# A change to a kernel

A Trainium2 kernel in raw Bass. Each change is traced through the code before it is run; then its result is given, and at the end why.

## The inputs

From the reference program:

~~~python
D_MODEL = 2048
BATCH = 1
SEQ = 512
DEPTH = 2
N_MIXERS = 2
N_A_LAYERS = (DEPTH + 1) // 2
N_B_LAYERS = DEPTH // 2
EPS = 1e-6
EXPAND = 2
CHUNK = 128
A_WIDTH = EXPAND * D_MODEL
A_GROUPS = 16
A_GROUP_DIM = A_WIDTH // A_GROUPS
B_HEAD_DIM = 128
B_HEADS = D_MODEL // B_HEAD_DIM
B_WIDTH = B_HEADS * B_HEAD_DIM
Q_BLOCK = 128
FORGET_BIAS_MEAN = 3.0
kernel_name = "hybrid_gmlp_fox_interleaved"
_drawn_inputs = setup_inputs
def setup_inputs(seed: int = 0) -> dict:
    key = jax.random.key(seed)
    ks = jax.random.split(key, 13)
    f32 = jnp.float32
    x = jax.random.normal(ks[0], (BATCH, SEQ, D_MODEL), f32)
    a_norm_g = 1.0 + 0.05 * jax.random.normal(ks[1], (N_A_LAYERS, D_MODEL), f32)
    a_w_in = jax.random.normal(ks[2], (N_A_LAYERS, D_MODEL, 3 * A_WIDTH), f32) * D_MODEL ** -0.5
    a_v_norm_g = 1.0 + 0.05 * jax.random.normal(ks[3], (N_A_LAYERS, A_WIDTH), f32)
    a_w_s = jax.random.normal(ks[4], (N_A_LAYERS, A_GROUPS, CHUNK, CHUNK), f32) * CHUNK ** -0.5
    a_b_s = 1.0 + 0.1 * jax.random.normal(ks[5], (N_A_LAYERS, A_GROUPS, CHUNK), f32)
    a_w_out = jax.random.normal(ks[6], (N_A_LAYERS, A_WIDTH, D_MODEL), f32) * A_WIDTH ** -0.5
    b_norm_g = 1.0 + 0.05 * jax.random.normal(ks[7], (N_B_LAYERS, D_MODEL), f32)
    b_w_in = jax.random.normal(ks[8], (N_B_LAYERS, D_MODEL, 4 * B_WIDTH + B_HEADS), f32) * D_MODEL ** -0.5
    b_f_bias = FORGET_BIAS_MEAN + 0.5 * jax.random.normal(ks[9], (N_B_LAYERS, B_HEADS), f32)
    b_q_norm_g = 1.0 + 0.05 * jax.random.normal(ks[10], (N_B_LAYERS, B_HEAD_DIM), f32)
    b_k_norm_g = 1.0 + 0.05 * jax.random.normal(ks[11], (N_B_LAYERS, B_HEAD_DIM), f32)
    b_w_out = jax.random.normal(ks[12], (N_B_LAYERS, B_WIDTH, D_MODEL), f32) * B_WIDTH ** -0.5
    return {"x": x, "a_norm_g": a_norm_g, "a_w_in": a_w_in, "a_v_norm_g": a_v_norm_g,
            "a_w_s": a_w_s, "a_b_s": a_b_s, "a_w_out": a_w_out,
            "b_norm_g": b_norm_g, "b_w_in": b_w_in, "b_f_bias": b_f_bias,
            "b_q_norm_g": b_q_norm_g, "b_k_norm_g": b_k_norm_g, "b_w_out": b_w_out}
def setup_inputs(seed=0):
    import zlib
    import numpy as np
    out = dict(_drawn_inputs(seed))
    spreads = {}
    factors = {'a_v_norm_g': 4.413, 'b_norm_g': 3.763, 'b_q_norm_g': 7.548, 'b_k_norm_g': 8.0}
    for name, (base, spread) in spreads.items():
        noise = np.random.default_rng([zlib.crc32(name.encode()), seed]).standard_normal(out[name].shape)
        drawn = base * np.exp(spread * noise) if base else spread * noise
        out[name] = __import__('jax').numpy.asarray(drawn.astype(out[name].dtype))
    for name, factor in factors.items():
        out[name] = (out[name] * factor).astype(out[name].dtype)
    return out
~~~

## The kernel

This version passes the check below. Parts that the changes do not touch are left out, as marked.

~~~python
from contextlib import ExitStack
import concourse.bass as bass
from concourse import mybir
F32 = mybir.dt.float32
F32R = mybir.dt.float32r
BF16 = mybir.dt.bfloat16
ACT = mybir.ActivationFunctionType
ALU = mybir.AluOpType
AX = mybir.AxisListType
ds = bass.ds
P = 128
EPS = 1e-6
def build_trunk(nc, x, a_norm_g, a_w_in, a_v_norm_g, a_w_s, a_b_s, a_w_out,
                b_norm_g, b_w_in, b_f_bias, b_q_norm_g, b_k_norm_g, b_w_out, out):
    SEQ, D = x.shape[1], x.shape[2]
    NT = SEQ // P
    KC = D // P
    AW = a_w_out.shape[1]
    G = a_w_s.shape[1]
    GD = AW // G
    H = b_f_bias.shape[1]
    HD = b_q_norm_g.shape[1]
    FB = 512
    NF = D // FB
    VB = AW // FB
    R = 4
    LEAD = R - 1
    X1 = FB // P
    OK = GD // P
    assert (NT, NF, GD, HD, OK, SEQ) == (4, 4, 256, P, 2, 512) and G == H == 16 == KC
    OT = NF * OK
    SCALE = float(HD) ** -0.5
    NEG = -1e30
    A0 = VB * KC
    AL = A0 + KC
    APAIR = 2 * (KC + OT)
    AE = AL + (G // 2 - 1) * APAIR
    B0 = AE + KC + 2 * OT
    BL = B0 + KC
    BPAIR = 2 * KC + OT
# ... lines 41 to 45 left out
    assert LAST == NF * 4
    assert A0 % R == AL % R == APAIR % R == AE % R == B0 % R == BPAIR % R == 0
# ... lines 48 to 51 left out
    a_out = a_w_out[0]
# ... lines 53 to 55 left out
    cum_dram = nc.dram_tensor("cum_rows", [H, SEQ], F32).ap()
    with ExitStack() as ctx:
        def sb(name, shape, dt=F32):
            return ctx.enter_context(nc.sbuf_tensor(name, shape, dt))
        def sem(name):
            return ctx.enter_context(nc.semaphore(name))
        acc = sb("acc", [P, NT, D])
        xh = sb("xh", [P, KC, SEQ], F32R)
        xl = sb("xl", [P, KC, SEQ], F32R)
        v_all = sb("v_all", [P, G * NT * GD])
# ... lines 66 to 73 stand in the diff
        ident = sb("ident", [P, P])
        ident_b = sb("ident_b", [P, P], BF16)
# ... lines 76 to 85 stand in the diff
        rstd = sb("rstd", [P, NT])
        hrstd = sb("hrstd", [P, NT])
        vsq = sb("vsq", [P, NT, VB])
        vms = sb("vms", [P, 2, NT])
        vrstd = sb("vrstd", [P, NT])
        qkss = sb("qkss", [P, NT, 2])
        qkms = sb("qkms", [P, NT, 2])
        qkr = sb("qkr", [P, NT, 2])
        nmax = sb("nmax", [P, NT])
# ... lines 95 to 101 stand in the diff
            at[0] += n
            return ap.rearrange(pattern, **sizes) if pattern else ap
        qk = part(NT * 2 * HD, "p (t s d) -> p t s d", t=NT, s=2)
        vn = part(NT * HD, "p (t d) -> p t d", t=NT)
        zb = part(NT * HD, "p (t d) -> p t d", t=NT)
        yb = part(NT * HD, "p (t d) -> p t d", t=NT)
        qT = part(SEQ)
        kT = part(SEQ)
# ... lines 110 to 112 left out
        cum_row = part(2 * SEQ, "p (b s) -> p b s", b=2)
# ... lines 114 to 117 left out
        rstd_row, f_lin, f_abs, f_min, f_log, f_one, cum_T = (part(SEQ)[0:H, :] for _ in range(7))
# ... lines 119 to 121 left out
        assert at[0] <= G * NT * GD
        y_last, y_last_lo = xh[:, KC - OK:, :], xl[:, KC - OK:, :]
        wf_hi, wf_lo = yh[:, 0, 0:KC * H], yl[:, 0, 0:KC * H]
        ps = [ctx.enter_context(nc.psum_tensor(f"ps{i}", [P, 4, 512], F32)) for i in range(2)]
        w_loaded = [sem(f"w_loaded{s}") for s in range(R)]
        hi_ready = sem("hi_ready")
        lo_ready = sem("lo_ready")
# ... lines 129 to 138 stand in the diff
        ssx_ready = sem("ssx_ready")
        msx_ready = sem("msx_ready")
        rstd_ready = sem("rstd_ready")
        hrstd_ready = sem("hrstd_ready")
        v_out = sem("v_out")
        vsq_ready = sem("vsq_ready")
# ... lines 145 to 151 stand in the diff
        ws_T_ready = sem("ws_T_ready")
# ... lines 153 to 159 stand in the diff
        y_ready = sem("y_ready")
        yT_psum = sem("yT_psum")
        yh_ready = sem("yh_ready")
        yl_ready = sem("yl_ready")
        sum_out = sem("sum_out")
# ... lines 165 to 205 left out
        def _(sp):
            def load(n, i, src, first=False):
                s = i % R
                if not first:
                    sp.wait_ge(lo_ready, n + (i - R + 1))
# ... lines 211 to 213 left out
                sp.dma_start(dst, src).then_inc(w_loaded[s], 16)
# ... lines 215 to 217 left out
            def a_block(n, off, g):
                for k in range(KC):
                    load(n, off + k, a_uz[k * P:(k + 1) * P, :, ds(g * GD, GD)])
# ... lines 221 to 239 left out
            with sp.Fori(0, G // 2 - 1) as j:
# ... lines 241 to 244 left out
                out_proj(n, 2 * KC + OT, a_out, j * (2 * GD) + GD)
            a_block(AE, 0, G - 1)
            out_proj(AE, KC, a_out, (G - 2) * GD)
            out_proj(AE, KC + OT, a_out, (G - 1) * GD)
# ... lines 249 to 257 left out
            for f, S, heads in LAST_BLOCKS:
                for h in heads:
                    load(BE, i, b_out[h * HD:(h + 1) * HD, f * FB:(f + 1) * FB])
                    i += 1
            for f in range(NF - 1):
                sp.wait_ge(bank_added, (NF + f + 1) * NT)
                sp.dma_start(out_t[:, :, f * FB:(f + 1) * FB],
                             acc[:, :, f * FB:(f + 1) * FB]).then_inc(out_stored, 16)
            for t in range(NT):
                sp.wait_ge(bank_added, (2 * NF - 1) * NT + t + 1)
                sp.dma_start(out_t[:, t, D - FB:D], acc[:, t, D - FB:D]).then_inc(out_stored, 16)
            sp.wait_ge(out_stored, 16 * (NF - 1 + NT))
        @block.gpsimd
        def _(pool):
            pool.memset(ident[:, :], 0.0).then_inc(const_ready, 1)
# ... lines 273 to 276 left out
            for m in (ident, ident_b):
# ... lines 278 to 281 left out
            def power(dst, src, n):
                return pool.tensor_tensor(dst, src, mhalf[:, 0:n], ALU.pow)
            pool.wait_ge(msx_ready, 1)
            power(rstd[:, :], msx[:, :], NT).then_inc(rstd_ready, 1)
# ... lines 286 to 296 stand in the diff
                pool.affine_select(out=ws_raw[:, s, :], in_=ws_raw[:, s, :], compare_op=ALU.is_ge,
                                   fill=0.0, base=0, pattern=[[-1, P]], channel_multiplier=1)\
# ... lines 299 to 312 stand in the diff
            pool.dma_start(fb_col[0:H, :], b_f_bias.rearrange("a h -> h a")).then_inc(gains_loaded, 16)
            pool.dma_start(wf_raw.rearrange("p (k h) -> p k h", h=H), b_f).then_inc(wf_loaded, 16)
            pool.memset(f_one, 1.0).then_inc(const_ready, 1)
            pool.wait_ge(msx_ready, 2)
            pool.wait_ge(hrstd_ready, 1)
            power(rstd[:, :], msx[:, :], NT).then_inc(rstd_ready, 1)
# ... lines 319 to 321 left out
            def load_cum(h, s, first=False):
                if not first:
                    pool.wait_ge(logits, (h - 1) * NT)
                pool.dma_start(cum_row[:, s, :], cum_dram[ds(h, 1), :].broadcast_to([P, SEQ]))\
# ... lines 326 to 329 left out
            load_cum(0, 0, first=True)
            load_cum(1, 1, first=True)
# ... lines 332 to 334 left out
                for s in range(2):
                    load_cum(j * 2 + s, s)
                    head_power(j * 2 + s)
        @block.scalar
# ... lines 339 to 346 stand in the diff
                s = i % R
                act.wait_ge(w_loaded[s], q * 16 + (i // R * 16 + 16))
                if not first:
                    act.wait_ge(tile_used, n + (i - R + 1))
                act.activation(w_hi[:, s, :], w_raw[:, s, :], ACT.Copy).then_inc(hi_ready, 1)
            def step(n, q, i):
                split(n, q, i + LEAD)
            def x_high(k, gain, done, S=1):
                act.wait_ge(xT_ready, done + k + 1)
                act.activation(xh[:, k, :], ps[S][:, k % 4, :], ACT.Copy,
                               scale=gain[:, k:k + 1]).then_inc(xh_ready, 1)
            def x_square(t, done):
# ... lines 359 to 365 stand in the diff
            split(0, 0, 2, first=True)
            for k in (2, 3):
                x_high(k, a_gain, 0)
            for k in range(KC):
                split(0, 0, k + LEAD, first=k + LEAD < R)
                if 4 <= k + 3 < KC:
                    x_high(k + 3, a_gain, 0)
# ... lines 373 to 377 left out
            def v_leave(n, i, S, b):
                act.wait_ge(tile_used, n + i)
                for t in range(NT):
                    act.activation(v[:, ds(b * 2, 2), t, :], ps[S][:, t, :].rearrange("p (g d) -> p g d", g=2),
                                   ACT.Gelu_apprx_tanh, scale=rstd[:, t:t + 1]).then_inc(v_out, 1)
# ... lines 383 to 389 stand in the diff
            for k in range(KC):
                step(KC, KC // R, k)
            v_leave(KC, KC, 1, 1)
            with act.Fori(1, VB // 2) as j:
                for e in range(2):
                    n, q = j * (2 * KC), j * (2 * KC // R)
# ... lines 396 to 431 stand in the diff
                out_steps(n, q, KC)
# ... lines 433 to 440 stand in the diff
                if k + 4 < KC:
                    x_high(k + 4, b_gain, KC)
                if k in (3, 5, 7, 9):
                    x_square((k - 3) // 2, NT)
                elif k == 10:
                    act.wait_ge(wf_loaded, 16)
                    act.activation(wf_hi, wf_raw, ACT.Copy).then_inc(wf_hi_ready, 1)
                elif k == 13:
# ... lines 449 to 451 left out
                    act.activation(f_abs, f_abs, ACT.Exp, scale=-1.0).then_inc(f_act, 1)
                    act.wait_ge(f_act, 2)
                    act.activation(f_abs, f_abs, ACT.Ln, bias=1.0).then_inc(f_act, 1)
            def head_leave(n, i, h, S):
                act.wait_ge(tile_used, n + i)
                act.wait_ge(yb_ready, h)
                for t in range(NT):
                    ins = act.activation(zb[:, t, :], ps[S][:, t, 3 * HD:4 * HD], ACT.Tanh,
                                         scale=hrstd[:, t:t + 1])
                ins.then_inc(tanh_b, 1)
                for t in range(NT):
                    ins = act.activation(vn[:, t, :], ps[S][:, t, 2 * HD:3 * HD], ACT.Copy,
                                         scale=rstd[:, t:t + 1])
                ins.then_inc(v_b, 1)
            def head_squares(h):
                act.wait_ge(qk_out, h + 1)
                act.wait_ge(probsT_psum, h)
                for t in range(NT):
                    for s in range(2):
                        ins = act.activation(probs[:, (2 * t + s) * P:(2 * t + s + 1) * P], qk[:, t, s, :],
                                             ACT.Square, scale=rstd[:, t:t + 1],
                                             accum_out=qkss[:, t, s:s + 1])
                ins.then_inc(qkss_ready, 1)
            def q_turned(h, O):
                act.wait_ge(qkT_psum, h * 2 + 1)
                act.activation(qT, ps[O][:, 0, :], ACT.Copy).then_inc(qT_ready, 1)
# ... lines 478 to 482 left out
                        .then_inc(probs_ready, 1)
            def probs_turned(h, O):
                act.wait_ge(probsT_psum, h + 1)
# ... lines 486 to 492 stand in the diff
                    step(n, q, off + k)
                    if k == 1:
                        head_squares(h - 1)
# ... lines 496 to 501 left out
                    elif k == 12:
                        y_turned(h - 1, 1 - S, hi)
                head_leave(n, off + KC, h, S)
            act.wait_ge(rstd_ready, 2)
            act.wait_ge(hrstd_ready, 2)
            head_leave(B0, KC, 0, 0)
            with act.Fori(0, H // 2 - 2) as j:
                n, q = j * BPAIR + BL, j * (BPAIR // R) + BL // R
                b_block(n, q, 0, j * 2 + 1, 1, yh[:, 0, :])
                b_block(n, q, KC, j * 2 + 2, 0, yh[:, 1, :])
                for i in range(OT):
                    step(n, q, 2 * KC + i)
            q = BE // R
            b_block(BE, q, 0, H - 3, 1, yh[:, 0, :])
            b_block(BE, q, KC, H - 2, 0, yh[:, 1, :])
            b_block(BE, q, 2 * KC, H - 1, 1, xh[:, 0, :])
            for i in range(LAST - LEAD):
# ... lines 519 to 527 left out
                elif i == 9:
                    y_turned(H - 1, 0, xh[:, 1, :])
        @block.tensor
        def _(pe):
            def tile(n, i, S, hi, lo, start, stop):
                s = i % R
                pe.wait_ge(lo_ready, n + (i + 1))
                for t in range(NT):
                    a, b = hi[:, t * P:(t + 1) * P], lo[:, t * P:(t + 1) * P]
                    pe.matmul(ps[S][:, t, :], a, w_hi[:, s, :], start=start, stop=False)
                    pe.matmul(ps[S][:, t, :], a, w_lo[:, s, :], start=False, stop=False)
                    mm = pe.matmul(ps[S][:, t, :], b, w_hi[:, s, :], start=False, stop=stop)
# ... lines 540 to 545 stand in the diff
                for t in range(NT):
                    mm = pe.transpose(ps[S][:, k % 4, t * P:(t + 1) * P],
                                      acc[:, t, k * P:(k + 1) * P], ident[:, :])
                mm.then_inc(xT_ready, 1)
            pe.wait_ge(const_ready, 7)
            pe.wait_ge(a_rows_loaded, 16)
            pe.transpose(ps[0][:, 0, 0:KC], a_rows[:, :], ident[0:KC, 0:KC]).then_inc(rows_T, 1)
# ... lines 553 to 561 stand in the diff
                for c in (2, 3) if k == 0 else (k + 3,):
                    if c < KC:
                        if c < X1:
# ... lines 565 to 568 left out
            for k in range(KC):
                in_tile(KC, k, k, 1)
            with pe.Fori(1, VB // 2) as j:
                for S in range(2):
                    pe.wait_ge(v_out, j * (2 * NT) + (S * NT - NT))
                    for k in range(KC):
                        in_tile(j * (2 * KC), S * KC + k, k, S)
# ... lines 576 to 607 stand in the diff
                for f in range(NF):
                    for gate in gates[f]:
                        pe.wait_ge(*gate)
                    for k in range(OK):
                        tile(n, off + f * OK + k, sets[f], hi[:, k, :], lo[:, k, :], k == 0, k == OK - 1)
                        if f * OK + k in inside:
                            inside[f * OK + k]()
            def a_out(n, off, g, S, count, leaves, inside={}, hi=yh, lo=yl):
                out_proj(n, off, [1 - S, S, 1 - S, S], hi, lo,
                         [[(yl_ready, count)],
                          [leaves],
                          [(sum_out, g * NF + 1)],
                          [(sum_out, g * NF + 2)]],
# ... lines 621 to 630 stand in the diff
                n = j * APAIR + AL
                for e in range(2):
                    g, S, off = j * 2 + (e + 1), 1 - e, e * (KC + OT)
                    a_block(n, off, g, S)
                    pe.wait_ge(mix_ready, g + 1)
                    a_out(n, off + KC, g, S, g, (block_out, g + 1))
# ... lines 637 to 650 stand in the diff
                pe.wait_ge(xl_ready, KC + max(k + 1, 4))
                in_tile(B0, k, k, 0)
                if k == 0:
                    pe.wait_ge(sum_out, S0)
                if k + 4 < KC:
                    turn_x(k + 4, KC)
                if k == 12:
                    pe.wait_ge(xl_ready, 2 * KC)
                    pe.wait_ge(rstd_ready, 2)
                    for t in range(NT):
                        mm = pe.transpose(ps[1][0:H, 1, t * P:(t + 1) * P],
                                          rstd[:, t:t + 1].broadcast_to([P, H]), ident[:, :])
                    mm.then_inc(rstdT_psum, 1)
                    pe.wait_ge(wf_lo_ready, 1)
                    for c in range(KC):
                        f_hi, f_lo = wf_hi[:, c * H:(c + 1) * H], wf_lo[:, c * H:(c + 1) * H]
                        o = ps[1][0:H, 0, :]
                        pe.matmul(o, f_hi, xh[:, c, :], start=(c == 0), stop=False)
                        pe.matmul(o, f_hi, xl[:, c, :], start=False, stop=False)
                        mm = pe.matmul(o, f_lo, xh[:, c, :], start=False, stop=(c == KC - 1))
                    mm.then_inc(f_psum, 1)
            pe.wait_ge(cumT_ready, 1)
            for t in range(NT):
                mm = pe.transpose(ps[1][:, 2, t * H:(t + 1) * H], cum_T[:, t * P:(t + 1) * P],
                                  ident[0:H, 0:H])
            mm.then_inc(cumc_psum, 1)
            def turn_qk(h, O):
                pe.wait_ge(heads_out, h + 1)
                pe.wait_ge(qk_normed, h + 1)
                for s in range(2):
                    for t in range(NT):
                        mm = pe.transpose(ps[O][:, s, t * P:(t + 1) * P], qk[:, t, s, :], ident[:, :])
                    mm.then_inc(qkT_psum, 1)
# ... lines 684 to 691 left out
            def turn_probs(h, O):
                pe.wait_ge(probs_ready, h * NT + NT)
                for b in range(NB):
                    mm = pe.transpose(ps[O][:, b // 4, b % 4 * P:(b % 4 + 1) * P],
                                      probs[:, b * P:(b + 1) * P], ident[:, :])
                mm.then_inc(probsT_psum, 1)
            def attend(h, O):
                pe.wait_ge(probsT_act, h + 1)
                pe.wait_ge(probsT_dve, h + 1)
                for i in range(NT):
                    for c in range(i + 1):
                        b = row_at[i] + c * P
                        mm = pe.matmul(ps[O][:, 3, i * P:(i + 1) * P], probs_T[:, b:b + P],
                                       vn[:, c, :], start=(c == 0), stop=(c == i))
                mm.then_inc(attended, 1)
            def turn_yb(h, O):
                pe.wait_ge(yb_ready, h + 1)
                for t in range(NT):
                    mm = pe.transpose(ps[O][:, 0, t * P:(t + 1) * P], yb[:, t, :], ident[:, :])
                mm.then_inc(yT_psum, 1)
            def b_block(n, off, h, S, added=None):
                for k in range(KC):
                    in_tile(n, off + k, k, S)
                    if k == 3 and added is not None:
                        pe.wait_ge(sum_out, added)
# ... lines 717 to 727 left out
            with pe.Fori(0, H // 2 - 2) as j:
                n = j * BPAIR + BL
                pe.wait_ge(sum_out, j * NF + (S0 - 1))
                b_block(n, 0, j * 2 + 1, 1, added=j * NF + S0)
                pe.wait_ge(yl_ready, j * 2 + (G + 1))
# ... lines 733 to 739 left out
            pe.wait_ge(sum_out, S1 - 1)
            b_block(BE, 0, H - 3, 1, added=S1)
            pe.wait_ge(yl_ready, G + H - 3)
            b_block(BE, KC, H - 2, 0)
            pe.wait_ge(yl_ready, G + H - 2)
# ... lines 745 to 747 left out
            for b, (f, S, heads) in enumerate(LAST_BLOCKS):
                if b == 0:
                    pe.wait_ge(yl_ready, G + H - 1)
# ... lines 751 to 753 left out
                for h in heads:
                    if h == H - 1:
                        pe.wait_ge(yl_ready, G + H)
                    s, n = (3 * KC + i) % R, BE + 3 * KC + i
                    pe.wait_ge(lo_ready, n + 1)
                    hi, lo, c = y_of[h]
                    for t in range(NT):
                        if h == heads[0] and before is not None:
                            pe.wait_ge(bank_added, before * NT + t + 1)
                        a, d = hi[:, c, t * P:(t + 1) * P], lo[:, c, t * P:(t + 1) * P]
                        pe.matmul(ps[S][:, t, :], a, w_hi[:, s, :], start=(h == heads[0]), stop=False)
                        pe.matmul(ps[S][:, t, :], a, w_lo[:, s, :], start=False, stop=False)
                        mm = pe.matmul(ps[S][:, t, :], d, w_hi[:, s, :], start=False,
                                       stop=(h == heads[-1]))
                        if h == heads[-1] and t < NT - 1:
                            mm.then_inc(bank_done, 1)
                    mm.then_inc(tile_used, 1)
# ... lines 771 to 783 left out
        def _(dve):
            def split(n, i):
                s = i % R
                dve.wait_ge(hi_ready, n + (i + 1))
                dve.tensor_tensor(w_lo[:, s, :], w_raw[:, s, :], w_hi[:, s, :].bitcast(F32),
                                  ALU.subtract).then_inc(lo_ready, 1)
            def step(n, i):
                split(n, i + LEAD)
            def x_low(k, gain, done, S=1):
                dve.wait_ge(xh_ready, done + k + 1)
                dve.scalar_tensor_tensor(xl[:, k, :], ps[S][:, k % 4, :], gain[:, k:k + 1],
                                         xh[:, k, :].bitcast(F32), ALU.mult, ALU.subtract)\
                    .then_inc(xl_ready, 1)
            def x_stats(layer):
                dve.wait_ge(ssx_ready, (layer + 1) * NT)
                dve.tensor_scalar(msx[:, :], ssx[:, :], 1.0 / D, EPS, ALU.mult, ALU.add)\
                    .then_inc(msx_ready, 1)
# ... lines 801 to 812 stand in the diff
            for k in (2, 3):
                x_low(k, a_gain, 0)
            for k in range(KC):
                step(0, k)
                if 4 <= k + 3 < KC:
                    x_low(k + 3, a_gain, 0)
            x_stats(0)
            for k in range(KC):
                step(KC, k)
# ... lines 822 to 872 stand in the diff
                    o = acc[:, 2 * b:2 * b + 2, f * FB:(f + 1) * FB]
                    ins = dve.tensor_tensor(o, ps[S][:, 2 * b:2 * b + 2, :], o, ALU.add)
                ins.then_inc(sum_out, 1)
# ... lines 876 to 883 stand in the diff
                step(A0, k)
                if k == 1:
                    dve.wait_ge(vsq_ready, NT * VB)
                    dve.tensor_reduce(vms[:, 0, :], vsq[:, :, :], AX.X, ALU.add).then_inc(vms_ready, 1)
                    dve.wait_ge(vms_ready, 1)
                    dve.tensor_scalar(vms[:, 1, :], vms[:, 0, :], 1.0 / AW, EPS, ALU.mult, ALU.add)\
# ... lines 890 to 912 stand in the diff
                    x_low(k + 4, b_gain, KC)
                if k == 10:
                    dve.wait_ge(wf_hi_ready, 1)
                    dve.tensor_tensor(wf_lo, wf_raw, wf_hi.bitcast(F32), ALU.subtract)\
                        .then_inc(wf_lo_ready, 1)
                elif k == 11:
                    x_stats(1)
                    dve.wait_ge(gains_loaded, 48)
                    dve.tensor_scalar(qg_row, qg_row, SCALE, None, ALU.mult).then_inc(gains_ready, 1)
                elif k == 13:
# ... lines 923 to 926 left out
                    dve.tensor_tensor(f_lin, ps[1][0:H, 0, :], rstd_row, ALU.mult).then_inc(f_step, 1)
                    dve.wait_ge(f_step, 2)
                    dve.tensor_scalar(f_min, f_lin, fb_col[0:H, :], 0.0, ALU.add, ALU.min)\
                        .then_inc(f_step, 1)
                elif k == 14:
# ... lines 932 to 936 left out
                    dve.tensor_tensor_scan(cum_T, f_one, f_log, 0.0, ALU.mult, ALU.add)\
# ... lines 938 to 943 left out
            def head_leave(n, i, h, S):
                dve.wait_ge(tile_used, n + i)
# ... lines 946 to 949 left out
                dve.scalar_tensor_tensor(zb[:, :, :], zb[:, :, :], 1.0, ps[S][:, :, 3 * HD:4 * HD],
                                         ALU.add, ALU.mult).then_inc(heads_out, 1)
# ... lines 952 to 955 left out
            def head_norm(h):
                dve.wait_ge(qkr_ready, h + 1)
                for s in range(2):
                    ins = dve.tensor_tensor(qkr[:, :, s], qkr[:, :, s], rstd[:, :], ALU.mult)
                ins.then_inc(qkr_scaled, 1)
                dve.wait_ge(qkr_scaled, h + 1)
                for t in range(NT):
                    for s, g in ((0, qg_row), (1, kg_row)):
                        ins = dve.scalar_tensor_tensor(qk[:, t, s, :], qk[:, t, s, :], qkr[:, t, s:s + 1], g,
                                                       ALU.mult, ALU.mult)
                ins.then_inc(qk_normed, 1)
# ... lines 967 to 969 left out
            def row_logits(h, i, O, s):
                dve.wait_ge(scores, h * NT + (i + 1))
                p = probs[:, row_at[i]:row_at[i + 1]]
                dve.scalar_tensor_tensor(p, ps[O][:, i, 0:(i + 1) * P],
                                         cum_col[:, i, ds(h, 1)], cum_row[:, s, 0:(i + 1) * P],
                                         ALU.add, ALU.subtract).then_inc(logits, 1)
                dve.wait_ge(logits, h * NT + (i + 1))
                dve.tensor_reduce(nmax[:, i:i + 1], p, AX.X, ALU.max, negate=True).then_inc(nmax_ready, 1)
            def probs_turned(h, O):
# ... lines 979 to 984 left out
                dve.tensor_tensor(rinv[:, :], rsum[:, :], hrstd[:, :], ALU.mult).then_inc(rinv_ready, 1)
            def gate_head(h, O):
                dve.wait_ge(attended, h + 1)
                dve.wait_ge(rinv_ready, h * 2 + 2)
                for i in range(NT):
                    ins = dve.scalar_tensor_tensor(yb[:, i, :], ps[O][:, 3, i * P:(i + 1) * P],
                                                   rinv[:, i:i + 1], zb[:, i, :], ALU.mult, ALU.mult)
                ins.then_inc(yb_ready, 1)
            def y_turned(h, O, hi, lo):
                dve.wait_ge(yh_ready, h + (G + 1))
                dve.tensor_tensor(lo, ps[O][:, 0, :], hi.bitcast(F32), ALU.subtract).then_inc(yl_ready, 1)
            def b_block(n, off, h, S, s, loads, hi, lo):
                for k in range(KC):
# ... lines 998 to 1004 left out
                    elif k == 5:
                        dve.wait_ge(cum_loaded[s], loads)
# ... lines 1007 to 1031 left out
            def add_last(b, f, S, tiles):
                for t in range(NT):
                    if t < NT - 1:
                        dve.wait_ge(bank_done, b * (NT - 1) + t + 1)
                    else:
                        dve.wait_ge(tile_used, BE + 3 * KC + tiles)
                    o = acc[:, t, f * FB:(f + 1) * FB]
                    dve.tensor_tensor(o, ps[S][:, t, :], o, ALU.add).then_inc(bank_added, 1)
# ... lines 1040 to 1081 left out
~~~

## The check

Each version is built for the chip and then run in the instruction-level simulator with its race detector on. The run must end, and the outputs must be finite and agree with the reference within bounds. A version can fail by a data race, a semaphore race, a deadlock, NaN or inf, wrong values, a read of memory that it has not written, or a refusal by the build. The simulator fills memory that was never written with NaN and refuses most reads of bytes that still belong to an earlier tile.

## Change 1, to the kernel above

~~~diff
--- before.py
+++ after.py
@@ -66,8 +66,9 @@
         v = v_all[:, :].rearrange("p (g c d) -> p g c d", g=G, c=NT)
         yh = sb("yh", [P, OK, SEQ], F32R)
         yl = sb("yl", [P, OK, SEQ], F32R)
-        ug = sb("ug", [P, NT, GD])
-        zz = sb("zz", [P, NT, GD])
+        ug = sb("ug", [P, OK, SEQ])
+        zz = sb("zz", [P, OK, SEQ])
+        ug_v, zz_v = (m[:, :, :].rearrange("p b (c d) -> p (b c) d", d=GD) for m in (ug, zz))
         w_raw = sb("w_raw", [P, R, FB])
         w_hi = sb("w_hi", [P, R, FB], F32R)
         w_lo = sb("w_lo", [P, R, FB], F32R)
@@ -76,10 +77,13 @@
         mask_b = sb("mask_b", [P, P], BF16)
         ws_raw = sb("ws_raw", [P, 2, P])
         ws_T = sb("ws_T", [P, P])
-        vg_row = sb("vg_row", [P, 2, GD])
+        vg_row = sb("vg_row", [P, GD])
+        bs_row = sb("bs_row", [P, P])
+        rstd_bc = sb("rstd_bc", [P, SEQ])
         a_rows = sb("a_rows", [KC, P])
-        rows = sb("rows", [KC + G, P])
-        cols = sb("cols", [P, 2 * KC + G])
+        b_rows = sb("b_rows", [KC, P])
+        a_gain = sb("a_gain", [P, KC])
+        b_gain = sb("b_gain", [P, KC])
         mhalf = sb("mhalf", [P, 2 * NT])
         ssx = sb("ssx", [P, NT])
         msx = sb("msx", [P, NT])
@@ -95,7 +99,6 @@
         first_use = sb("first_use", [P, 1])
         rsum = sb("rsum", [P, NT])
         rinv = sb("rinv", [P, NT])
-        a_gain, b_gain, b_s_cols = cols[:, 0:KC], cols[:, KC:2 * KC], cols[:, 2 * KC:]
         at = [0]
         def part(n, pattern=None, **sizes):
             ap = v_all[:, at[0]:at[0] + n]
@@ -129,10 +132,10 @@
         tile_used = sem("tile_used")
         x_loaded = [sem(f"x_loaded{c}") for c in range(X1 + NF - 1)]
         a_rows_loaded = sem("a_rows_loaded")
-        rows_loaded = sem("rows_loaded")
+        b_rows_loaded = sem("b_rows_loaded")
         const_ready = sem("const_ready")
         rows_T = sem("rows_T")
-        cols_ready = sem("cols_ready")
+        gain_ready = sem("gain_ready")
         xT_ready = sem("xT_ready")
         xh_ready = sem("xh_ready")
         xl_ready = sem("xl_ready")
@@ -145,7 +148,10 @@
         vms_ready = sem("vms_ready")
         vrstd_ready = sem("vrstd_ready")
         ws_loaded = [sem("ws_loaded0"), sem("ws_loaded1")]
-        vg_loaded = [sem("vg_loaded0"), sem("vg_loaded1")]
+        vg_loaded = sem("vg_loaded")
+        bs_loaded = sem("bs_loaded")
+        bc_psum = sem("bc_psum")
+        bc_ready = sem("bc_ready")
         mask_turn = sem("mask_turn")
         ws_masked = sem("ws_masked")
         ws_T_psum = sem("ws_T_psum")
@@ -153,7 +159,9 @@
         v_normed = sem("v_normed")
         mixed = sem("mixed")
         mix_ready = sem("mix_ready")
-        u_ready = sem("u_ready")
+        z_scaled = sem("z_scaled")
+        u_scaled = sem("u_scaled")
+        gelu_ready = sem("gelu_ready")
         tanh_ready = sem("tanh_ready")
         block_out = sem("block_out")
         gate_step = sem("gate_step")
@@ -286,11 +294,17 @@
             def load_group(g, s, first=False):
                 if not first:
                     pool.wait_ge(ws_T_psum, g - 1)
-                    pool.wait_ge(v_normed, g - 1)
                 pool.dma_start(ws_raw[:, s, :], a_w_s[0, ds(g, 1)].rearrange("a t s -> t (a s)"))\
                     .then_inc(ws_loaded[s], 16)
-                pool.dma_start(vg_row[:, s, :], a_v_norm_g[0:1, ds(g * GD, GD)].broadcast_to([P, GD]))\
-                    .then_inc(vg_loaded[s], 16)
+            def load_rows(g, first=False):
+                if not first:
+                    pool.wait_ge(v_normed, g)
+                pool.dma_start(vg_row[:, :], a_v_norm_g[0:1, ds(g * GD, GD)].broadcast_to([P, GD]))\
+                    .then_inc(vg_loaded, 16)
+                if not first:
+                    pool.wait_ge(mix_ready, g)
+                pool.dma_start(bs_row[:, :], a_b_s[0, ds(g, 1)].broadcast_to([P, P]))\
+                    .then_inc(bs_loaded, 16)
             def mask_group(g, s, count):
                 pool.wait_ge(ws_loaded[s], count)
                 pool.sem_inc(mask_turn, 1)
@@ -299,14 +313,17 @@
                     .then_inc(ws_masked, 1)
             load_group(0, 0, first=True)
             load_group(1, 1, first=True)
+            load_rows(0, first=True)
             mask_group(0, 0, 16)
             pool.wait_ge(vms_ready, 2)
             power(vrstd[:, :], vms[:, 1, :], NT).then_inc(vrstd_ready, 1)
             mask_group(1, 1, 16)
+            load_rows(1)
             with pool.Fori(1, G // 2) as j:
                 for s in range(2):
                     load_group(j * 2 + s, s)
                     mask_group(j * 2 + s, s, j * 16 + 16)
+                    load_rows(j * 2 + s)
             pool.wait_ge(y_ready, G)
             pool.dma_start(qg_row, b_q_norm_g[0:1, :].broadcast_to([P, HD])).then_inc(gains_loaded, 16)
             pool.dma_start(kg_row, b_k_norm_g[0:1, :].broadcast_to([P, HD])).then_inc(gains_loaded, 16)
@@ -339,8 +356,8 @@
         def _(act):
             act.dma_start(a_rows[:, :], a_norm_g[0].rearrange("(k p) -> k p", p=P))\
                 .then_inc(a_rows_loaded, 16)
-            for r, src in ((0, b_norm_g[0].rearrange("(k p) -> k p", p=P)), (KC, a_b_s[0])):
-                act.dma_start(rows[r:r + src.shape[0], :], src).then_inc(rows_loaded, 16)
+            act.dma_start(b_rows[:, :], b_norm_g[0].rearrange("(k p) -> k p", p=P))\
+                .then_inc(b_rows_loaded, 16)
             act.wait_ge(const_ready, 4)
             act.activation(first_use[:, :], mhalf[:, 0:1], ACT.Copy)
             def split(n, q, i, first=False):
@@ -359,7 +376,7 @@
                 act.activation(junk, acc[:, t, :], ACT.Square, accum_out=ssx[:, t:t + 1])\
                     .then_inc(ssx_ready, 1)
                 act.wait_ge(ssx_ready, done + t + 1)
-            act.wait_ge(cols_ready, 1)
+            act.wait_ge(gain_ready, 1)
             for k in range(2):
                 x_high(k, a_gain, 0)
                 split(0, 0, k, first=True)
@@ -383,7 +400,7 @@
                 act.wait_ge(vsq_ready, b * NT)
                 for t in range(NT):
                     act.wait_ge(v_out, b * NT + (t + 1))
-                    act.activation((ug, zz)[t // 2][:, t % 2 * 2:t % 2 * 2 + 2, :], v[:, ds(b * 2, 2), t, :],
+                    act.activation((ug_v, zz_v)[t // 2][:, t % 2 * 2:t % 2 * 2 + 2, :], v[:, ds(b * 2, 2), t, :],
                                    ACT.Square, accum_out=vsq[:, t, ds(b, 1)]).then_inc(vsq_ready, 1)
             act.wait_ge(rstd_ready, 1)
             v_leave(0, KC, 0, 0)
@@ -396,36 +413,29 @@
                     for k in range(KC):
                         step(n, q, e * KC + k)
                     v_leave(n, (e + 1) * KC, e, j * 2 + e)
-            act.wait_ge(hrstd_ready, 1)
-            def leave(n, i, g, S):
-                act.wait_ge(tile_used, n + i)
-                act.wait_ge(y_ready, g)
-                act.wait_ge(yT_psum, g)
-                for t in range(NT):
-                    ins = act.activation(ug[:, t, :], ps[S][:, t, 0:GD], ACT.Gelu_apprx_tanh,
-                                         scale=rstd[:, t:t + 1])
-                ins.then_inc(u_ready, 1)
-                for t in range(NT):
-                    ins = act.activation(zz[:, t, :], ps[S][:, t, GD:2 * GD], ACT.Tanh,
-                                         scale=hrstd[:, t:t + 1])
-                ins.then_inc(tanh_ready, 1)
-            def y_high(O, count, hi=yh):
-                act.wait_ge(yT_psum, count)
-                act.activation(hi[:, :, :], ps[O][:, 0:OK, :], ACT.Copy).then_inc(yh_ready, 1)
+            def leave(g, S):
+                act.wait_ge(z_scaled, g + 1)
+                act.activation(ps[S][:, OK:, :], zz[:, :, :], ACT.Tanh, scale=0.5).then_inc(tanh_ready, 1)
+                act.wait_ge(u_scaled, g + 1)
+                act.activation(ug[:, :, :], ug[:, :, :], ACT.Gelu_apprx_tanh).then_inc(gelu_ready, 1)
+            def y_high(count, hi=yh):
+                act.wait_ge(y_ready, count)
+                act.activation(hi[:, :, :], ug[:, :, :], ACT.Copy).then_inc(yh_ready, 1)
             def a_block(n, q, off, g, S):
                 for k in range(KC):
                     step(n, q, off + k)
                     if k == 2:
-                        y_high(1 - S, g)
-                leave(n, off + KC, g, S)
+                        act.wait_ge(tile_used, n + off)
+                        y_high(g)
+                leave(g, S)
             def out_steps(n, q, off, inside=None):
                 for i in range(OT):
                     step(n, q, off + i)
-                    if i == OT - 2 and inside:
-                        inside()
+                    if inside and i == inside[0]:
+                        inside[1]()
             for k in range(KC):
                 step(A0, A0 // R, k)
-            leave(A0, KC, 0, 0)
+            leave(0, 0)
             with act.Fori(0, G // 2 - 1) as j:
                 n, q = j * APAIR + AL, j * (APAIR // R) + AL // R
                 a_block(n, q, 0, j * 2 + 1, 1)
@@ -433,8 +443,8 @@
                 a_block(n, q, KC + OT, j * 2 + 2, 0)
                 out_steps(n, q, 2 * KC + OT)
             a_block(AE, AE // R, 0, G - 1, 1)
-            out_steps(AE, AE // R, KC, lambda: y_high(0, G, y_last))
-            out_steps(AE, AE // R, KC + OT, lambda: [x_high(k, b_gain, KC, 0) for k in range(4)])
+            out_steps(AE, AE // R, KC, (4, lambda: y_high(G, y_last)))
+            out_steps(AE, AE // R, KC + OT, (OT - 2, lambda: [x_high(k, b_gain, KC, 0) for k in range(4)]))
             act.wait_ge(y_ready, G)
             for k in range(KC):
                 step(B0, B0 // R, k)
@@ -486,7 +496,7 @@
                 act.activation(probs_T[:, 0:8 * P].rearrange("p (b c) -> p b c", b=2),
                                ps[O][:, 0:2, :], ACT.Copy).then_inc(probsT_act, 1)
             def y_turned(h, O, hi):
-                act.wait_ge(yT_psum, h + (G + 1))
+                act.wait_ge(yT_psum, h + 1)
                 act.activation(hi, ps[O][:, 0, :], ACT.Copy).then_inc(yh_ready, 1)
             def b_block(n, q, off, h, S, hi):
                 for k in range(KC):
@@ -540,6 +550,15 @@
                 mm.then_inc(tile_used, 1)
             def in_tile(n, i, k, S):
                 tile(n, i, S, xh[:, k, :], xl[:, k, :], k == 0, k == KC - 1)
+            def in_tile_fm(n, i, k, S):
+                s = i % R
+                pe.wait_ge(lo_ready, n + (i + 1))
+                for f in range(FB // P):
+                    a, b = w_hi[:, s, f * P:(f + 1) * P], w_lo[:, s, f * P:(f + 1) * P]
+                    pe.matmul(ps[S][:, f, :], a, xh[:, k, :], start=(k == 0), stop=False)
+                    pe.matmul(ps[S][:, f, :], a, xl[:, k, :], start=False, stop=False)
+                    mm = pe.matmul(ps[S][:, f, :], b, xh[:, k, :], start=False, stop=(k == KC - 1))
+                mm.then_inc(tile_used, 1)
             def turn_x(k, done, S=1):
                 if k >= 4:
                     pe.wait_ge(xl_ready, done + k - 3)
@@ -553,9 +572,9 @@
             for k in range(2):
                 pe.wait_ge(x_loaded[k], 16)
                 turn_x(k, 0)
-            pe.wait_ge(rows_loaded, 32)
-            pe.transpose(ps[0][:, 1, 0:KC + G], rows[:, :], ident[0:KC + G, 0:KC + G]).then_inc(rows_T, 1)
-            pe.wait_ge(cols_ready, 2)
+            pe.wait_ge(b_rows_loaded, 16)
+            pe.transpose(ps[0][:, 1, 0:KC], b_rows[:, :], ident[0:KC, 0:KC]).then_inc(rows_T, 1)
+            pe.wait_ge(gain_ready, 2)
             for k in range(KC):
                 pe.wait_ge(xl_ready, k + 1)
                 in_tile(0, k, k, 0)
@@ -576,32 +595,24 @@
             def turn_ws(g, s, O):
                 pe.wait_ge(ws_masked, g + 1)
                 pe.transpose(ps[O][:, 3, 0:P], ws_raw[:, s, :], ident[:, :]).then_inc(ws_T_psum, 1)
-            def turn_y(O, count):
-                pe.wait_ge(y_ready, count)
-                for c in range(OK):
-                    for t in range(NT):
-                        mm = pe.transpose(ps[O][:, c, t * P:(t + 1) * P],
-                                          ug[:, t, c * P:(c + 1) * P], ident[:, :])
-                mm.then_inc(yT_psum, 1)
             def mix(g, O):
                 pe.wait_ge(ws_T_ready, g + 1)
                 pe.wait_ge(v_normed, g + 1)
-                for c in range(2):
-                    mm = pe.matmul(ps[O][:, 2 + c, :], ws_T[:, :],
-                                   v[:, ds(g, 1), 2 * c:2 * c + 2, :].rearrange("p g c d -> p (g c d)"),
-                                   start=True, stop=True)
+                for f in range(OK):
+                    for c in range(NT):
+                        mm = pe.matmul(ps[O][:, 2 + f, c * P:(c + 1) * P], zz_v[:, c, f * P:(f + 1) * P],
+                                       ws_T[:, :], start=True, stop=True)
                 mm.then_inc(mixed, 1)
             def a_block(n, off, g, S):
                 O = 1 - S
                 pe.wait_ge(sum_out, g * NF - 1)
                 pe.wait_ge(mix_ready, g)
                 for k in range(KC):
-                    in_tile(n, off + k, k, S)
+                    in_tile_fm(n, off + k, k, S)
                     if k == 3:
                         pe.wait_ge(sum_out, g * NF)
                         pe.wait_ge(block_out, g)
                         turn_ws(g, S, O)
-                        turn_y(O, g)
                     elif k == 8:
                         mix(g, O)
             def out_proj(n, off, sets, hi, lo, gates, inside={}):
@@ -621,10 +632,14 @@
                          inside)
             pe.wait_ge(v_out, NT * (VB - 1))
             for k in range(KC):
-                in_tile(A0, k, k, 0)
+                in_tile_fm(A0, k, k, 0)
                 if k == 3:
                     pe.wait_ge(v_out, NT * VB)
                     turn_ws(0, 0, 1)
+                    for t in range(NT):
+                        mm = pe.transpose(ps[1][:, 0, t * P:(t + 1) * P],
+                                          rstd[:, t:t + 1].broadcast_to([P, P]), ident[:, :])
+                    mm.then_inc(bc_psum, 1)
                 elif k == 8:
                     mix(0, 1)
             with pe.Fori(0, G // 2 - 1) as j:
@@ -637,14 +652,12 @@
             g = G - 1
             a_block(AE, 0, g, 1)
             pe.wait_ge(mix_ready, g + 1)
-            def turn_last_y():
-                pe.wait_ge(sum_out, g * NF + 3)
-                turn_y(0, G)
             def turn_first_x():
                 pe.wait_ge(sum_out, G * NF + 3)
                 for k in range(4):
                     turn_x(k, KC, 0)
-            a_out(AE, KC, g, 1, g, (block_out, g + 1), {OT - 2: turn_last_y})
+            a_out(AE, KC, g, 1, g, (block_out, g + 1))
+            pe.wait_ge(sum_out, g * NF + 3)
             a_out(AE, KC + OT, G, 1, G, (sum_out, g * NF + 4), {OT - 2: turn_first_x}, y_last, y_last_lo)
             S0 = NF * (G + 1)
             for k in range(KC):
@@ -801,12 +814,12 @@
                 dve.wait_ge(rstd_ready, layer + 1)
                 dve.tensor_scalar(hrstd[:, :], rstd[:, :], 0.5, None, ALU.mult).then_inc(hrstd_ready, 1)
             dve.wait_ge(rows_T, 1)
-            dve.tensor_copy(a_gain, ps[0][:, 0, 0:KC]).then_inc(cols_ready, 1)
-            dve.wait_ge(cols_ready, 1)
+            dve.tensor_copy(a_gain[:, :], ps[0][:, 0, 0:KC]).then_inc(gain_ready, 1)
+            dve.wait_ge(gain_ready, 1)
             x_low(0, a_gain, 0)
             split(0, 0)
             dve.wait_ge(rows_T, 2)
-            dve.tensor_copy(cols[:, KC:], ps[0][:, 1, 0:KC + G]).then_inc(cols_ready, 1)
+            dve.tensor_copy(b_gain[:, :], ps[0][:, 1, 0:KC]).then_inc(gain_ready, 1)
             x_low(1, a_gain, 0)
             split(0, 1)
             split(0, 2)
@@ -822,51 +835,55 @@
             with dve.Fori(1, VB // 2) as j:
                 for k in range(2 * KC):
                     step(j * (2 * KC), k)
-            def v_norm(g, s, count):
-                dve.wait_ge(vg_loaded[s], count)
+            def v_norm(g):
+                dve.wait_ge(vg_loaded, g * 16 + 16)
                 for c in range(NT):
-                    a = v[:, ds(g, 1), c, :].rearrange("p g d -> p (g d)")
-                    ins = dve.scalar_tensor_tensor(a, a, vrstd[:, c:c + 1], vg_row[:, s, :],
-                                                   ALU.mult, ALU.mult)
+                    ins = dve.scalar_tensor_tensor(zz_v[:, c, :], v[:, ds(g, 1), c, :].rearrange("p g d -> p (g d)"),
+                                                   vrstd[:, c:c + 1], vg_row[:, :], ALU.mult, ALU.mult)
                 ins.then_inc(v_normed, 1)
             def ws_leave(g, O):
                 dve.wait_ge(ws_T_psum, g + 1)
                 dve.tensor_copy(ws_T[:, :], ps[O][:, 3, 0:P]).then_inc(ws_T_ready, 1)
             def mix_leave(g, O):
                 dve.wait_ge(mixed, g + 1)
-                dve.tensor_scalar(v[:, ds(g, 1), :, :].rearrange("p g c d -> p (g c d)"),
-                                  ps[O][:, 2:4, :].rearrange("p b c -> p (b c)"),
-                                  b_s_cols[:, ds(g, 1)], None, ALU.add).then_inc(mix_ready, 1)
-            def y_low(O, count, hi=yh, lo=yl):
+                dve.wait_ge(bs_loaded, g * 16 + 16)
+                dve.tensor_tensor(v[:, ds(g, 1), :, :].rearrange("p g c (h t) -> p (g c h) t", t=P),
+                                  ps[O][:, 2:4, :].rearrange("p b (c t) -> p (b c) t", t=P),
+                                  bs_row[:, :].unsqueeze(1).broadcast_to([P, OK * NT, P]), ALU.add)\
+                    .then_inc(mix_ready, 1)
+            def y_low(count, hi=yh, lo=yl):
                 dve.wait_ge(yh_ready, count)
-                dve.tensor_tensor(lo[:, :, :], ps[O][:, 0:OK, :], hi[:, :, :].bitcast(F32),
+                dve.tensor_tensor(lo[:, :, :], ug[:, :, :], hi[:, :, :].bitcast(F32),
                                   ALU.subtract).then_inc(yl_ready, 1)
-            def leave(g, S):
-                dve.wait_ge(u_ready, g + 1)
+            def leave(n, i, g, S):
+                factors = rstd_bc[:, :].unsqueeze(1).broadcast_to([P, OK, SEQ])
+                dve.wait_ge(tile_used, n + i)
+                dve.tensor_tensor(zz[:, :, :], ps[S][:, OK:, :], factors, ALU.mult).then_inc(z_scaled, 1)
+                dve.tensor_tensor(ug[:, :, :], ps[S][:, 0:OK, :], factors, ALU.mult).then_inc(u_scaled, 1)
+                dve.wait_ge(tanh_ready, g + 1)
+                dve.scalar_tensor_tensor(zz[:, :, :], ps[S][:, OK:, :], 1.0, zz[:, :, :],
+                                         ALU.add, ALU.mult).then_inc(block_out, 1)
+                dve.wait_ge(gelu_ready, g + 1)
                 dve.wait_ge(mix_ready, g + 1)
                 dve.tensor_tensor(ug[:, :, :], ug[:, :, :],
-                                  v[:, ds(g, 1), :, :].rearrange("p g c d -> p (g c) d"), ALU.mult)\
-                    .then_inc(gate_step, 1)
-                dve.wait_ge(tanh_ready, g + 1)
-                dve.scalar_tensor_tensor(zz[:, :, :], zz[:, :, :], 1.0, ps[S][:, :, GD:2 * GD],
-                                         ALU.add, ALU.mult).then_inc(block_out, 1)
+                                  v[:, ds(g, 1), :, :].rearrange("p g (b c) d -> p (g b) (c d)", b=OK),
+                                  ALU.mult).then_inc(gate_step, 1)
                 dve.wait_ge(gate_step, g + 1)
                 dve.wait_ge(block_out, g + 1)
-                for t in range(NT):
-                    ins = dve.scalar_tensor_tensor(ug[:, t, :], ug[:, t, :], hrstd[:, t:t + 1], zz[:, t, :],
-                                                   ALU.mult, ALU.mult)
-                ins.then_inc(y_ready, 1)
-            def a_block(n, off, g, S, loads):
+                dve.scalar_tensor_tensor(ug[:, :, :], ug[:, :, :], 0.5, zz[:, :, :],
+                                         ALU.mult, ALU.mult).then_inc(y_ready, 1)
+            def a_block(n, off, g, S):
                 for k in range(KC):
                     step(n, off + k)
                     if k == 0:
-                        v_norm(g, S, loads)
+                        dve.wait_ge(y_ready, g)
+                        v_norm(g)
                     elif k == 2:
                         ws_leave(g, 1 - S)
-                        y_low(1 - S, g)
+                        y_low(g)
                     elif k == 7:
                         mix_leave(g, 1 - S)
-                leave(g, S)
+                leave(n, off + KC, g, S)
             def add_out(n, i, f, S):
                 dve.wait_ge(tile_used, n + i)
                 for b in range(2):
@@ -876,8 +893,8 @@
             def out_steps(n, off, sets, inside=None):
                 for i in range(OT):
                     step(n, off + i)
-                    if i == OT - 2 and inside:
-                        inside()
+                    if inside and i == inside[0]:
+                        inside[1]()
                     if i % OK == OK - 1:
                         add_out(n, off + i + 1, i // OK, sets[i // OK])
             for k in range(KC):
@@ -890,23 +907,26 @@
                         .then_inc(vms_ready, 1)
                 elif k == 2:
                     ws_leave(0, 1)
+                    dve.wait_ge(bc_psum, 1)
+                    dve.tensor_copy(rstd_bc[:, :], ps[1][:, 0, :]).then_inc(bc_ready, 1)
                 elif k == 4:
                     dve.wait_ge(vrstd_ready, 1)
-                    v_norm(0, 0, 16)
+                    v_norm(0)
                 elif k == 7:
                     dve.wait_ge(v_out, NT * VB)
                     dve.tensor_copy(vms[:, 0, :], vrstd[:, :]).then_inc(sum_out, NF)
                     mix_leave(0, 1)
-            leave(0, 0)
+            dve.wait_ge(bc_ready, 1)
+            leave(A0, KC, 0, 0)
             with dve.Fori(0, G // 2 - 1) as j:
                 n = j * APAIR + AL
-                a_block(n, 0, j * 2 + 1, 1, j * 16 + 16)
+                a_block(n, 0, j * 2 + 1, 1)
                 out_steps(n, KC, [0, 1, 0, 1])
-                a_block(n, KC + OT, j * 2 + 2, 0, j * 16 + 32)
+                a_block(n, KC + OT, j * 2 + 2, 0)
                 out_steps(n, 2 * KC + OT, [1, 0, 1, 0])
-            a_block(AE, 0, G - 1, 1, 8 * G)
-            out_steps(AE, KC, [0, 1, 0, 1], lambda: y_low(0, G, y_last, y_last_lo))
-            out_steps(AE, KC + OT, [0, 1, 0, 1], lambda: [x_low(k, b_gain, KC, 0) for k in range(4)])
+            a_block(AE, 0, G - 1, 1)
+            out_steps(AE, KC, [0, 1, 0, 1], (4, lambda: y_low(G, y_last, y_last_lo)))
+            out_steps(AE, KC + OT, [0, 1, 0, 1], (OT - 2, lambda: [x_low(k, b_gain, KC, 0) for k in range(4)]))
             for k in range(KC):
                 step(B0, k)
                 if k + 4 < KC:
~~~

### Trace

1. The diff in order.
- Buffers: `ug`, `zz` become [P,2,512] with views `ug_v`, `zz_v`; `vg_row` loses a slot; `bs_row`, `rstd_bc`, `b_rows`, `a_gain`, `b_gain` are new; `rows`, `cols` go.
- Semaphores: `b_rows_loaded`, `gain_ready`, one `vg_loaded`, `bs_loaded`, `bc_psum`, `bc_ready`, `z_scaled`, `u_scaled`, `gelu_ready`.
- Pool: `load_group` loses the gain load; `load_rows` is new.
- ACT: `b_rows` DMA, square outputs, `leave`, `y_high`, `out_steps`, the `yT_psum` count.
- PE: `in_tile_fm`, gain transpose, no `turn_y`, `mix` turned round, the `rstd` transposes, last-group gates.
- DVE: gain copies, `v_norm`, `mix_leave`, `y_low`, `leave`, `a_block`, the A0 block.

2. Space. Big tensors: acc, xh, xl 32 KiB each, v_all 64, yh, yl, ug, zz 4 each, three weight rings 8 each: 200 KiB = 204800 bytes. Added: ident 512, ident_b and mask_b 512, ws_raw 1024, ws_T 512, vg_row 1024, bs_row 512, rstd_bc 2048, a_rows and b_rows 1024, gains 128: 212096. Fourteen small tensors padded to 32 bytes give 448 and vsq 128: 212672. The Trainium skill's SBUF page gives about 208 KiB usable, 212992. It fits by a thin margin.

3. Gains. `b_rows` is [16,128]; the transpose to `ps[0][:, 1, 0:KC]` waits `b_rows_loaded` 16. DVE copies to `a_gain` and `b_gain`; PE waits `gain_ready` 2 before writing ps[0]. ACT waits only 1, for `a_gain`; its `b_gain` read comes far later, behind DVE increments that follow the copy. Ordered.

4. Feature-major tile. `w_hi[:, s, f*P:(f+1)*P]` is stationary and `xh[:, k, :]` moving, so bank f holds 128 features by 512 tokens. The weight tile is u (256) then z (256): banks 0,1 are u, banks 2,3 z. Each bank has its own start at k==0 and stop at the last k. All operands are F32R as before. The three products match the old set.

5. `rstd_bc`. Transposing `rstd[:, t:t+1].broadcast_to([P,P])` leaves rstd of token p in column t*128+p of every partition, the layout of xh's columns. Does PE know that rstd is written? It waits `v_out` NT*VB, incremented by ACT after `rstd_ready`. Bank 0 of ps[1] is free by that same wait. DVE at k==2 waits `bc_psum`, sent after PE's tile 3, while DVE has split through tile 5, so no cycle. The next write of that bank, block 1, follows the `sum_out` seed that DVE issues at k==7 after the copy.

6. Spatial mix. `zz_v[:, c, f*P:(f+1)*P]` is [s, d], `ws_T` is [s, t], so bank 2+f column c*128+t holds the mixed value of feature d. Eight starts lie in two banks, but each region is one complete matmul, so clearing the bits loses nothing. Bank 3 also held ws^T; `ws_T_ready` comes after DVE's copy of it. `mix_leave` writes v flat as b*512+c*128+t; `leave` regroups "p g (b c) d -> p (g b) (c d)" with b=2, again b*512+c*256+d. These agree. The bias depends on t, and `bs_row` broadcasts it over the eight 128-column runs. Each instruction has one PSUM input.

7. Row loads, by hand. load_rows(0) takes both counts to 16; v_norm(0) waits 16. load_rows(1) waits `v_normed` 1, then `mix_ready` 1; each count reaches 32. g=15 waits 15 and DVE waits 256. At most one load per semaphore is in flight, so no intermediate count can satisfy a wait. Does Pool block a mask that block g needs? mask_group(2) precedes load_rows(2); mask_group(3) follows it, needing `mix_ready` 2 from block 1 and `ws_T_psum` 2. Block 1 needs ws_masked 2, issued before load_rows(1). No cycle. The removed `v_normed` wait in `load_group` protected only vg_row.

8. zz serves as normalised v and as z. v_norm(g) writes it after `y_ready` g; ACT's tanh read of group g-1 ended before `tanh_ready`, on which DVE waited. PE's mix reads after `v_normed` g+1. DVE overwrites zz in `leave` after `mix_leave` waited `mixed` g+1. For g=0 the ACT squares used zz as scratch; `vrstd_ready` follows `vsq_ready` NT*VB. Closed.

9. `leave`, group 0: DVE waits tile_used A0+16, writes zz from banks 2,3, then ug from banks 0,1. Could ACT's tanh collide with that second op in PSUM? It writes `ps[S][:, OK:, :]` after `z_scaled` 1, banks 2,3, while DVE reads banks 0,1: different banks, which the skill's PSUM page permits. ACT may write fp32 to PSUM. DVE then waits `tanh_ready` and forms (tanh+1)*zz. ACT's gelu waits `u_scaled`; DVE's gate waits `gelu_ready` and `mix_ready`. Result: gelu(u)·mixed·z·0.5·(1+tanh(z/2)), z scaled by rstd. The old formula used hrstd on raw z; the same value. No wait on each side precedes its supplier, so no deadlock.

10. PSUM reuse. out_proj f=1 writes ps[S] after `block_out` g+1, which follows tanh's write and DVE's reads; the u read is earlier on DVE's FIFO. f=0 writes 1-S after `mix_ready` g+1. Block g enters ps[S] after `sum_out` g*4-1; turn_ws enters the other set after g*4. The seed 4 plus four per out_proj agrees for g=1 (4) and g=15 (60).

11. yh, yl, ug. ACT at k==2 waits `tile_used` n+off, meaning the previous projection's tiles, the readers of yh and yl, are finished; g=1 gives AL. DVE's y_low waits `yh_ready` g, so yl is covered too. DVE rewrites ug in `leave` g after that y_low, hence after ACT's read. Dropping `turn_y` removed PE's y wait, but PE's projection waits `yl_ready`.

12. Last group. At i==4, step(4) has waited tile_used AE+KC+4, so block tiles no longer read xh chunks 14,15 before `y_last` lands there. PE waits sum_out 63 before f=0 on set 0 and 64 before f=1 on set 1, then `yl_ready` 16. turn_first_x waits 67, when f=2 has left ps[0]. Good.

13. Attention counts. A groups no longer raise `yT_psum`; turn_yb alone does, so h+1 is right. `yh_ready` and `yl_ready` still count G from phase A. ACT's dropped hrstd wait has no reader left in phase A; rstd is overwritten only after `y_ready` G. Other uses of these names in omitted lines cannot be checked.

14. Forecast: the riskiest new access is ACT's tanh write into z's PSUM banks, closed by `act.wait_ge(z_scaled, g + 1)` before and `block_out` after. What remains is the thin SBUF margin. A pass is expected.

Verdict before the run: it passes the check (chance of passing: 86 in 100).

### Result

The version passed the check.

## Why change 1 passed

A near version failed with a data race:

~~~text
PsumBankConflict: PSUM bank conflict (core 0): PE WRITE(ps0) and the earlier DVE READ(ps0) both use PSUM bank 0, partitions 0-31, and nothing orders them: the earlier instruction is DVE instruction #838 and engine PE is only synchronized with DVE instructions through #837.
Prior Instruction I-8656 : DVE TensorTensor wait:S[tile_used]>=502 out=[dt.float32@acc_set+1024:[[8192, 128], [2048, 2], [1, 512]]] in=[dt.float32@ps0_set:[[2048, 128], [1, 1024]], dt.float32@acc_set+1024:[[8192, 128], [2048, 2], [1, 512]]] op=AluOpType.add 
[cut]
~~~

From that version to this one:

~~~diff
--- before.py
+++ after.py
@@ -658,4 +658,5 @@
                     turn_x(k, KC, 0)
             a_out(AE, KC, g, 1, g, (block_out, g + 1))
+            pe.wait_ge(sum_out, g * NF + 3)
             a_out(AE, KC + OT, G, 1, G, (sum_out, g * NF + 4), {OT - 2: turn_first_x}, y_last, y_last_lo)
             S0 = NF * (G + 1)
~~~

The tightest place is the first use of `ps[0]` by the last projection. Apart from each tile's own `lo_ready` wait, `out_proj` gates its `f=0` tiles there only by `(yl_ready, count)` with count 16. DVE raises `yl_ready` 16 at `i == 4`, before `add_out` for `f=2` of the preceding projection, which reads the same set at `i == 5`.

`pe.wait_ge(sum_out, g * NF + 3)` closes it. With g=15 it waits for 63: the seed 4, fourteen projections of 4, then three adds.

The near version lacks that line. Its message names DVE #838 with `tile_used>=502`: AE is 480, plus 16, plus 6 tiles, so this is the `f=2` add, and `acc_set+1024` is column 2*512. PE's write to bank 0 of ps0 likely is the first matmul of the second projection. #837 likely is DVE's split at `i == 5`, whose `lo_ready` 505 that tile awaits; it is issued just before the add.

Before the change, `turn_last_y` made this wait inside the first projection; the change removes that function and restates the wait alone. The rule is from the PSUM page and the message: two engines must not touch one bank and quadrant unordered.

The trace in hindsight. The forecast was right. Step 12 decided it: "PE waits sum_out 63 before f=0 on set 0" is the wait whose absence produced the near version's conflict, and its counts 63, 64 and 67 recount correctly.

Step 12 only misorders one wait, since the code waits for `yl_ready` 16 between 63 and 64, before `f=0`, not after 64.

Step 14 ranked the tanh write into z's banks as riskiest; the near run shows the reuse of set 0 was the place one line guards, though step 12 had closed it. Step 2's total (212672 bytes of about 208 KiB) rested on left-out lines holding no further allocation, and the accepted build settles that it fits. Step 13 rested on left-out uses of the renamed or recounted semaphores; the pass shows no fault there in the simulator. No chip run is shown.

To carry over. When a change removes a helper that contained a semaphore wait, check whether the next writer of the same PSUM set relied on that wait, and whether any remaining gate is signalled after the last read of that bank rather than just before it.
